# A change to a kernel

A Trainium2 kernel in Tile. Each change is traced through the code before it is run; then its result is given, and at the end why.

## The inputs

From the reference program:

~~~python
D_MODEL = 1024
BATCH = 1
SEQ = 512
DEPTH = 2
HEAD_DIM = 64
N_A_LAYERS = DEPTH // 2
N_B_LAYERS = DEPTH - N_A_LAYERS
MEM_LEN = 256
MEM_HEADS = 4
MEM_W = MEM_HEADS * HEAD_DIM
RWKV_HEADS = (D_MODEL - MEM_W) // HEAD_DIM
RWKV_W = RWKV_HEADS * HEAD_DIM
DECAY_LORA = 64
AAA_LORA = 64
GATE_LORA = 128
RWKV_SHIFT_W = 3 * RWKV_W + DECAY_LORA + AAA_LORA + GATE_LORA
A_IN_W = RWKV_SHIFT_W + MEM_W
DIL_GROUPS = ((128, 1), (512, 4), (2048, 16))
DIL_GROUP_HEADS = 4
DIL_HEADS = len(DIL_GROUPS) * DIL_GROUP_HEADS
DIL_W = DIL_HEADS * HEAD_DIM
DIL_OUT_W = DIL_GROUP_HEADS * HEAD_DIM
BLOCK = 128
NUM_BUCKETS = 32
MAX_DISTANCE = 2048
D_FF = 2816
NORM_EPS = 1e-6
LNX_EPS = 64e-5
NEG_INF = -1e30
kernel_name = 'yoco_rwkv7_dilated_macaron_hybrid'
~~~

The reference program's inputs, by name, type and shape:

~~~text
x: float32 [1, 512, 1024]
mem: float32 [1, 256, 1024]
ffn_pre_norm: float32 [2, 1024]
ffn_pre_w_in: float32 [2, 1024, 5632]
ffn_pre_w_out: float32 [2, 2816, 1024]
mix_norm: float32 [2, 1024]
ffn_post_norm: float32 [2, 1024]
ffn_post_w_in: float32 [2, 1024, 5632]
ffn_post_w_out: float32 [2, 2816, 1024]
mem_norm: float32 [2, 1024]
mem_w_kv: float32 [2, 1024, 512]
mem_q_norm: float32 [2, 64]
mem_k_norm: float32 [2, 64]
a_w_in: float32 [1, 1024, 2816]
a_shift_mu: float32 [1, 2560]
a_w0: float32 [1, 768]
a_w_up: float32 [1, 64, 768]
a_a0: float32 [1, 768]
a_a_up: float32 [1, 64, 768]
a_g_up: float32 [1, 128, 768]
a_kk_scale: float32 [1, 768]
a_k_a: float32 [1, 768]
a_r_k: float32 [1, 12, 64]
a_lnx_g: float32 [1, 768]
a_lnx_b: float32 [1, 768]
a_w_out: float32 [1, 1024, 1024]
b_w_q: float32 [1, 1024, 1024]
b_q_norm: float32 [1, 64]
b_w_out: float32 [1, 512, 1024]
kv_norm: float32 [1024]
kv_w: float32 [1024, 1536]
kv_k_norm: float32 [64]
rel_bias: float32 [32, 12]
~~~

## The kernel

This version passes the check below. Parts that the changes do not touch are left out, as marked.

~~~python
# ... lines 1 to 5 stand in the diff
from concourse import mybir
from concourse._compat import with_exitstack
F32 = mybir.dt.float32
F32R = mybir.dt.float32r
AF = mybir.ActivationFunctionType
ALU = mybir.AluOpType
AX = mybir.AxisListType
PSUM = bass.MemoryType.PSUM
P = 128
T = 512
D = 1024
KD = D // P
FF = 2816
NF = FF // P
HD = 64
NPAIR = 6
MEM = 256
C = 64
WB = 4
NCH = T // C
# ... lines 26 to 30 left out
LEVELS = (2, 4, 8, 16, 32)
def t5_buckets(dist):
    dist = np.maximum(np.asarray(dist), 0)
    large = 16 + (
        np.log(np.maximum(dist, 1).astype(np.float32) / np.float32(16.0))
        / np.float32(math.log(128.0))
        * np.float32(16.0)
    ).astype(np.int32)
    return np.where(dist < 16, dist, np.minimum(large, 31))
def constants():
# ... lines 41 to 56 stand in the diff
    for v in range(9):
        if v < 7:
            dist = (3 - v) + DIL * diff
            ok = (dist >= 0) & (dist <= 128)
        elif v == 7:
            dist, ok = DIL * diff, diff >= 0
        else:
            dist, ok = DIL * diff, (diff >= 0) & (diff % 4 == 0)
# ... lines 65 to 71 stand in the diff
    return np.ascontiguousarray(w.reshape(k // P, P, f // P, P).transpose(2, 1, 0, 3))
def swapped(n):
    return np.arange(n).reshape(-1, 2, HD)[:, ::-1].reshape(-1)
def pack(x, mem, ffn_pre_norm, ffn_pre_w_in, ffn_pre_w_out, mix_norm, ffn_post_norm, ffn_post_w_in,
         ffn_post_w_out, mem_norm, mem_w_kv, mem_q_norm, mem_k_norm, a_w_in, a_shift_mu, a_w0, a_w_up,
         a_a0, a_a_up, a_g_up, a_kk_scale, a_k_a, a_r_k, a_lnx_g, a_lnx_b, a_w_out, b_w_q, b_q_norm,
         b_w_out, kv_norm, kv_w, kv_k_norm, rel_bias):
    a = {}
# ... lines 80 to 82 left out
    order = np.concatenate([np.arange(2304, 2560)] + [
        np.concatenate([768 + j * P + np.arange(P), j * P + np.arange(P), 1536 + sw[j * P:(j + 1) * P]])
        for j in range(NPAIR)] + [np.arange(2560, 2816)])
# ... lines 86 to 92 left out
    a["wa_out"] = tiles_of(a_w_out[0][np.concatenate([sw, np.arange(768, 1024)])])
    a["wb_q"] = tiles_of(b_w_q[0])
    a["wb_out"] = tiles_of(b_w_out[0][np.r_[256:512, 0:256]])
    a["w_kv"] = tiles_of(kv_w)
    a["lo_up"] = np.concatenate([a_w_up[0], a_a_up[0]], 0)
    a["g_up"] = a_g_up[0][:, sw]
    a["rel"] = rel_bias
    vec = []
    def col(v):
        vec.append(np.asarray(v).reshape(-1, P))
        return sum(x.shape[0] for x in vec) - vec[-1].shape[0]
    at = {}
    for l in range(2):
        at[f"g{l}0"], at[f"g{l}m"], at[f"g{l}1"] = col(ffn_pre_norm[l]), col(mix_norm[l]), col(ffn_post_norm[l])
        at[f"gmem{l}"] = col(mem_norm[l])
        at[f"mq{l}"], at[f"mk{l}"] = col(np.tile(mem_q_norm[l], 2)), col(np.tile(mem_k_norm[l], 2))
    at["gkv"] = col(kv_norm)
    at["kvk"], at["bq"] = col(np.tile(kv_k_norm, 2)), col(np.tile(b_q_norm[0], 2))
    at["mu"] = col(a_shift_mu[0][order[:2560]])
    at["w0"], at["a0"], at["kks"], at["ka"] = col(a_w0[0]), col(a_a0[0]), col(a_kk_scale[0]), col(a_k_a[0])
    at["rk"] = col(a_r_k[0].reshape(-1))
    at["lg"], at["lb"] = col(a_lnx_g[0][sw]), col(a_lnx_b[0][sw])
    a["vec"] = np.concatenate(vec, 0).T
    a["cst"], a["hot"], a["neg"] = constants()
    return {k: np.ascontiguousarray(v) for k, v in a.items()}, at
BANKS = {"mm": 2, "sc": 4, "py": 2}
def chunks(t):
    return t.rearrange("p (c u) -> p c u", u=C)
def blocks(t):
    return t.rearrange("p (b c) u -> p b c u", c=2)
# ... lines 123 to 129 stand in the diff
    def __init__(self, net, gain, square=True, n=T, pool=None, tags=("uh", "ul"), sums="vector", place=None, later=False):
        self.net, self.gain, self.square, self.n, self.place = net, gain, square, n, place
        self.pool, self.tags = pool or net.xp, tags
        self.parts, self.acc = [], None
        self.sums, self.later, self.left = getattr(net.nc, sums), later, []
    def add(self, x):
        net, nc, n = self.net, self.net.nc, self.n
        j = len(self.parts)
        if self.place:
            h, l = self.place(j)
        else:
            h, l = (self.pool.tile([P, n], F32R, tag=t, bufs=KD, name=net.nm(t)) for t in self.tags)
        net.split_into(h, l, x, net.v(self.gain, j))
        self.parts.append((h, l))
        if self.square:
            self.left.append(x)
            if not self.later:
                self.squares()
    def squares(self):
        net, nc = self.net, self.net.nc
        for x in self.left:
            sq = net.xp.tile([P, T], F32, tag="sq", bufs=3, name=net.nm("sq"))[:, :self.n]
            nc.scalar.activation(sq, x, AF.Square)
            if self.acc is not None:
                self.sums.tensor_tensor(sq, sq, self.acc, op=ALU.add)
            self.acc = sq
        self.left = []
    def rstd(self, ps):
        net, nc, n = self.net, self.net.nc, self.n
        nc.tensor.matmul(ps[:, :n], net.ones, self.acc, start=True, stop=True)
        r = net.xp.tile([P, T], F32, tag="rstd", bufs=2, name=net.nm("rstd"))[:, :n]
        nc.scalar.activation(r, ps[:, :n], AF.Sqrt, bias=net.eps, scale=1.0 / D)
        nc.vector.reciprocal(r, r)
        return r
WAIT, FREE = "wait", "free"
class Meter:
    def __init__(self):
        self.clock = dict(tensor=0.0, vector=0.0, scalar=0.0, gpsimd=0.0)
# ... lines 168 to 173 stand in the diff
            n *= s
        psum = ins[0].tensor.name in self.banks
        if engine == "tensor":
# ... lines 177 to 183 stand in the diff
            return 0.1 + n * (0.0022 if op.startswith("tensor_tensor") else 0.001)
        if op == "reciprocal":
            return 0.07 + n * 0.0063
        fast = op in ("tensor_scalar", "tensor_copy") and not psum
        return 0.07 + 0.06 * extra + n * (0.00052 if fast else 0.00104)
    def note(self, engine, op, args, kw):
        aps = [a for a in list(args) + list(kw.values()) if isinstance(a, bass.AP)]
        out, ins = aps[0], aps[1:]
# ... lines 192 to 195 left out
        end = start + self.cost(engine, op, out, ins, sum(a.shape[-1] == 1 for a in ins))
# ... lines 197 to 202 left out
    def follow(self, slots, n, tile):
        slots.append(tile.tensor.name)
# ... lines 205 to 207 left out
class Engine:
    def __init__(self, meter, name, real):
        self._meter, self._name, self._real = meter, name, real
# ... lines 211 to 218 left out
class Core:
    def __init__(self, nc):
        self.meter = Meter()
        self.sync = nc.sync
        for n in self.meter.clock:
            setattr(self, n, Engine(self.meter, n, getattr(nc, n)))
def weave(meter, strands):
    live = [[0.0, None, s] for s in strands]
    for x in live:
        x[0] = meter.clock["tensor"]
    while live:
        now = meter.clock["tensor"]
# ... lines 231 to 236 left out
        meter.end = max(now, cur[0])
# ... lines 238 to 244 left out
        elif said is WAIT:
            cur[0] = meter.end
def until(test):
    if not test():
        yield test
def run(gen):
    for _ in gen:
        pass
class Net:
    def __init__(self, tc, ctx, ap, at):
        self.tc, self.nc, self.ap, self.at = tc, Core(tc.nc), ap, at
        self.meter = self.nc.meter
        self.cp = ctx.enter_context(tc.tile_pool(name="const", bufs=1))
        self.wp = ctx.enter_context(tc.tile_pool(name="weights", bufs=2))
# ... lines 259 to 262 left out
    def nm(self, s):
        self.n += 1
        return f"{s}_{self.n}"
    def take(self, pool, shape, dtype, tag, bufs):
        t = pool.tile(shape, dtype, tag=tag, bufs=bufs, name=self.nm(tag))
        if pool.space == PSUM:
            self.meter.banks.add(t.tensor.name)
        self.meter.follow(self.slots.setdefault((id(pool), tag), []), bufs, t)
        return t
    def load_vectors(self):
        nc = self.nc
        self.vec = self.cp.tile(list(self.ap["vec"].shape), F32, name="vec")
        nc.sync.dma_start(self.vec, self.ap["vec"])
# ... lines 276 to 282 left out
    def load_constants(self):
        nc = self.nc
        width = self.ap["cst"].shape[1]
# ... lines 286 to 288 left out
        for n, w in zip(CONST_N, CONST_W):
            setattr(self, n, t[:, off:off + w])
            off += w
    def v(self, name, j=0):
        c = self.at[name] + j
        return self.vec[:, c:c + 1]
    def weight(self, src):
        nc = self.nc
        nb = src.shape[1]
# ... lines 298 to 302 left out
        lo = self.take(self.wp, [P, WB, P], F32R, "wlo", 4)[:, :nb]
        nc.scalar.activation(hi, raw, AF.Copy)
        self.split += 1
        eng = nc.vector if self.split % 2 and not self.busy_vector else nc.gpsimd
        eng.tensor_tensor(lo, raw, hi.bitcast(F32), op=ALU.subtract)
        return hi, lo
    busy_vector = False
    ready = ()
    def dense(self, jobs, mov, side=1):
        nk = jobs[0][1].shape[1]
        for c in range(0, nk, WB):
            for g in range(0, len(jobs), side):
                two = [(ps, *self.weight(src[:, c:min(c + WB, nk)])) for ps, src in jobs[g:g + side]]
                for k in range(c, min(c + WB, nk)):
                    xh, xl = mov[k]
                    first, last = k == 0, k == nk - 1
# ... lines 319 to 323 left out
    def split_into(self, hi, lo, src, gain=None):
# ... lines 325 to 331 left out
    def add_state(self, old, j, ps, nexts, dst, scale=None, permute=False, x=None):
# ... lines 333 to 345 left out
    def ffn(self, xin, which, u, nexts, dst, permute=False, before=(), within=None, after=None):
        nc, tc = self.nc, self.tc
        w1, w2 = self.ap[f"w1_{which}"], self.ap[f"w2_{which}"]
        with ExitStack() as ctx:
            hp = ctx.enter_context(tc.tile_pool(name=self.nm("ffn"), bufs=2, reuse_waits="tile"))
            pp = ctx.enter_context(tc.tile_pool(name=self.nm("ffnps"), bufs=8, space=PSUM, reuse_waits="tile"))
            def bank():
                return self.take(pp, [P, T], F32, "fps", 8)
            h = []
            lead = [(bank(), bank()) for _ in range(2)]
            run(self.dense([(b, w1[m + i * NF]) for m in range(2) for i, b in enumerate(lead[m])], u.parts, 2))
            r = u.rstd(bank())
            for m in range(NF):
# ... lines 359 to 370 left out
                gs = hp.tile([P, T], F32, tag="gs", name=self.nm("gs"))
                nc.vector.tensor_tensor(gs, g, r, op=ALU.mult)
                nc.scalar.activation(gs, gs, AF.Silu)
                hm = hp.tile([P, T], F32, tag="hm", name=self.nm("hm"))
                nc.vector.tensor_tensor(hm, up, gs, op=ALU.mult)
                hh = hp.tile([P, T], F32R, tag="hh", bufs=NF, name=self.nm("hh"))
                hl = hp.tile([P, T], F32R, tag="hl", bufs=NF, name=self.nm("hl"))
                self.split_into(hh, hl, hm)
                h.append((hh, hl))
            for j in range(KD):
                ps = bank()
                old = self.xp.tile([P, T], F32, tag="xin", bufs=2, name=self.nm("xin"))
# ... lines 383 to 388 left out
    def memory_operand(self, layer, tmp, bank, place, to):
        nc = self.nc
        u = Operand(self, f"gmem{layer}", n=MEM, place=place)
        for j in range(KD):
            x = tmp()
            nc.sync.dma_start(x, self.ap["memT"][:, j])
            u.add(x)
            yield WAIT
        to.append(u)
        for _ in range(8):
            yield FREE
        to.append(u.rstd(bank("sc")))
    def memory_kv(self, layer, tmp, bank, operand, out):
        nc = self.nc
        u, r, w = *operand, self.ap[f"wmem_{layer}"]
        kh, vt = out
        tiles = [bank("mm")[:, :MEM] for _ in range(4)]
        for j in (0, 2):
            yield from self.dense([(tiles[j], w[j]), (tiles[j + 1], w[j + 1])], u.parts)
        for j, ps in enumerate(tiles):
            t = tmp()
            nc.vector.tensor_tensor(t, ps, r, op=ALU.mult)
            if j < 2:
                yield from self.head_norm(kh[:, j], t, self.v(f"mk{layer}"), tmp, bank, MEM)
            else:
                yield WAIT
                tp = bank("sc")[:, :MEM]
                for b in range(2):
                    nc.tensor.transpose(tp[:, b * P:(b + 1) * P], t[:, b * P:(b + 1) * P], self.ident)
                nc.scalar.activation(vt[:, :, (j - 2) * P:(j - 1) * P], tp.rearrange("p (b u) -> p b u", u=P), AF.Copy)
                yield FREE
    def head_norm(self, out, t, gain, tmp, bank, n):
# ... lines 421 to 424 left out
        ps = bank("sc")[:, :n]
        nc.tensor.matmul(ps, self.same, sq, start=True, stop=True)
        nc.scalar.activation(sq, ps, AF.Sqrt, bias=self.eps, scale=1.0 / HD)
        yield WAIT
        yield from self.invert(sq)
        nc.vector.scalar_tensor_tensor(out, t, gain, sq, op0=ALU.mult, op1=ALU.mult)
        yield WAIT
    def invert(self, t):
        for c in range(0, t.shape[-1], P):
            self.nc.vector.reciprocal(t[:, c:c + P], t[:, c:c + P])
            yield WAIT
    def memory_attention(self, e, qn, kv, pool, bank, outs):
        nc = self.nc
        kh, vt = kv
        for j in range(2):
            yield from until(lambda: j in qn)
            rows = own(e)
            for h in range(2):
                lg = bank("sc", (P, 2, MEM))
                for i in range(2):
                    b = 2 * h + i
                    nc.tensor.matmul(lg[:, i], qn[j][rows, b * P:(b + 1) * P], kh[rows, j], start=True, stop=True,
                                     skip_group_check=True)
                mx = pool.tile([P, 2], F32, tag="mx", bufs=4, name=self.nm("mx"))
                sm = pool.tile([P, 2], F32, tag="sm", bufs=4, name=self.nm("sm"))
                nc.vector.tensor_reduce(mx, lg, axis=AX.X, op=ALU.max)
                nc.vector.tensor_scalar(mx, mx, -0.125, None, op0=ALU.mult)
                pr = self.big(*self.probs, (P, 2, MEM))
                for i in range(2):
                    nc.scalar.activation(pr[:, i], lg[:, i], AF.Exp, bias=mx[:, i:i + 1], scale=0.125,
# ... lines 455 to 457 left out
                for i in range(2):
                    nc.vector.tensor_scalar(pr[:, i], pr[:, i], sm[:, i:i + 1], None, op0=ALU.mult)
                yield WAIT
                pt = bank("sc", (P, 2, MEM))
                for k in range(2):
                    for i in range(2):
                        nc.tensor.transpose(pt[:, k, i * P:(i + 1) * P], pr[:, i, k * P:(k + 1) * P], self.ident)
                ptb = self.tmp().rearrange("p (k u) -> p k u", k=2)
                nc.scalar.activation(ptb, pt, AF.Copy)
                yield WAIT
                po = bank("sc")[:, :MEM]
                for k in range(2):
                    nc.tensor.matmul(po[rows], vt[:, k, j * P + e * HD:j * P + (e + 1) * HD], ptb[:, k],
                                     start=k == 0, stop=k == 1, skip_group_check=True)
                nc.scalar.activation(outs[j][rows, h * MEM:(h + 1) * MEM], po[rows], AF.Copy)
                yield FREE
    def mixer_a(self, xin, u, kv, mid, nexts, dst, after):
        nc, tc = self.nc, self.tc
        w = self.ap["wa_in"]
        with ExitStack() as ctx:
            pool = ctx.enter_context(tc.tile_pool(name="mixa", bufs=1, reuse_waits="tile"))
            pp = ctx.enter_context(tc.tile_pool(name="psa", bufs=2, space=PSUM, reuse_waits="tile"))
            def bank(tag, shape=(P, T)):
                return self.take(pp, list(shape), F32, tag, BANKS[tag])
            self.bank, self.pool, self.tmps, self.probs = bank, pool, 8, ("krv", 6)
# ... lines 483 to 496 stand in the diff
                if b is None:
                    nc.vector.tensor_scalar(t, src, m, None, op0=ALU.mult)
                else:
                    nc.vector.tensor_scalar(t, src, m, b, op0=ALU.mult, op1=ALU.add)
                return t
            self.cols = dict(hw0=derived("w0", 0.5), ha0=derived("a0", 0.5), nkks=derived("kks", -1.0),
                             hka=derived("ka", 0.5), oka=derived("ka", -0.5, 1.0))
            om = [self.big("y", 8) for _ in range(2)]
# ... lines 505 to 510 stand in the diff
            ys = []
            def shifted(ps, m, out):
                p = pool.tile([P, T + 1], F32, tag="pshift", bufs=2, name=self.nm("p"))
                nc.gpsimd.memset(p[:, 0:1], 0.0)
                nc.vector.tensor_tensor(p[:, 1:], ps, rr[0], op=ALU.mult)
                d = self.tmp()
                nc.gpsimd.tensor_tensor(d, p[:, :T], p[:, 1:], op=ALU.subtract)
                nc.vector.scalar_tensor_tensor(out, d, self.v("mu", m), p[:, 1:], op0=ALU.mult, op1=ALU.add)
            def projections():
                ps = [bank("mm"), bank("mm")]
                for i, step in enumerate(self.dense([(ps[0], w[0]), (ps[1], w[1])], u.parts, 2)):
                    if i == 4:
                        rr.append(u.rstd(bank("sc")))
                    yield step
                shifted(ps[0], 0, self.lo)
                nc.scalar.activation(self.lo[:HD], self.lo[:HD], AF.Tanh)
                shifted(ps[1], 1, self.gl)
                nc.scalar.activation(self.gl, self.gl, AF.Tanh, scale=0.5)
                nc.vector.tensor_scalar(self.gl, self.gl, 0.5, 0.5, op0=ALU.mult, op1=ALU.add)
                for j in range(NPAIR):
                    yield from until(lambda: j < 2 or self.made[j - 2])
                    self.lora[j] = pool.tile([P, 2, P], F32, tag="lora", bufs=3, name=self.nm("lora"))
                    nc.sync.dma_start(self.lora[j][:, 0], self.ap["lo_up"][:, j * P:(j + 1) * P])
                    nc.sync.dma_start(self.lora[j][:, 1], self.ap["g_up"][:, j * P:(j + 1) * P])
                    tiles = []
                    for i in range(3):
                        ps = bank("mm")
                        yield from self.dense([(ps, w[2 + 3 * j + i])], u.parts)
                        t = self.big("krv", 6)
                        shifted(ps, 2 + 3 * j + i, t)
                        tiles.append(t)
                    self.krv[j] = tiles
                for i in range(2):
                    ps = bank("mm")
                    yield from self.dense([(ps, w[20 + i])], u.parts)
                    nc.vector.tensor_tensor(om[i], ps, rr[0], op=ALU.mult)
                    q.append(om[i])
            qn = {}
            def memory(e):
                yield from until(lambda: len(q) > e)
                yield from self.head_norm(om[e], q[e], self.v("mq0"), self.tmp, bank, T)
                qn[e] = om[e]
                yield from until(lambda: self.made[NPAIR - 1])
                yield from self.memory_attention(e, qn, kv, pool, bank, om)
            def spare():
                return tuple(self.xp.tile([P, T], F32R, tag=t, bufs=KD, name=self.nm(t)) for t in ("uh", "ul"))
            def prepare():
# ... lines 558 to 567 stand in the diff
                    y = self.big("y", 8)
                    yield from self.rwkv_finish(j, y)
                    ys.append(y)
            def first_pass():
                yield from until(lambda: len(ys) >= NPAIR - 1)
                parts = [spare() for _ in ys[:NPAIR - 1]]
                for p, y in zip(parts, ys):
                    self.split_into(*p, y)
                    yield WAIT
                yield from self.project_out(xin, parts, 0, "wa_out", bank, [], mid)
            self.busy_vector = True
            weave(self.meter, [finish(), scan(0), scan(1), prepare(), memory(0), memory(1), projections(), first_pass()])
            pairs = [self.big("AR", 2, (P, 2, T), F32R) for _ in range(2)]
            parts = [(t[:, 0], t[:, 1]) for t in pairs] + [tuple(self.big("krv", 6, dtype=F32R) for _ in range(2))]
            for p, y in zip(parts, (ys[5], om[0], om[1])):
                self.split_into(*p, y)
            run(self.project_out(mid, parts, 5, "wa_out", bank, nexts, dst, ("py", "mm", "sc", "sc"), 4, ys + om))
            self.busy_vector = False
            after()
    def big(self, tag, bufs=1, shape=(P, T), dtype=F32):
        return self.take(self.pool, list(shape), dtype, tag, bufs)
    def tmp(self):
        return self.big("tmp", self.tmps)
    def turned(self, src):
        ps = self.bank("sc", (P, 4, P))
        for b in range(4):
            self.nc.tensor.transpose(ps[:, b], src(b), self.ident)
        return ps
    def rwkv_prepare(self, j):
        nc = self.nc
        vec, gp, act, pe = nc.vector, nc.gpsimd, nc.scalar, nc.tensor
# ... lines 599 to 612 stand in the diff
        sq = self.tmp()
        act.activation(sq, k, AF.Square, scale=col["nkks"])
        L = self.tmp()
        vec.tensor_tensor_scan(L, self.reset, lw, 0.0, op0=ALU.mult, op1=ALU.add)
        yield WAIT
        E = self.big("E", 2, (P, NCH, C + 1))
        gp.memset(E[:, :, 0:1], 1.0)
        act.activation(E[:, :, 1:], chunks(L), AF.Exp)
        yield WAIT
        Ei = self.tmp()
        act.activation(Ei, L, AF.Exp, scale=-1.0)
        ss = self.bank("sc")
        pe.matmul(ss, self.same, sq, start=True, stop=True)
# ... lines 626 to 628 left out
        vec.tensor_scalar(inv, inv, 1e-12, None, op0=ALU.max)
        yield from self.invert(inv)
        kk = inv
        vec.scalar_tensor_tensor(kk, k, col["nkks"], inv, op0=ALU.mult, op1=ALU.mult)
        yield WAIT
        AR = self.big("AR", 2, (P, 4, 2, P))
        gp.tensor_tensor(half(AR[:, :, 0, :]), half(kk.rearrange("p (b u) -> p b u", u=P)), blocks(E[:, :, 0:C]),
                         op=ALU.mult)
        b2 = self.tmp()
        vec.scalar_tensor_tensor(b2, ta, 1.0, kk, op0=ALU.add, op1=ALU.mult)
        yield WAIT
        beta = self.big("beta")
        vec.scalar_tensor_tensor(beta, b2, -0.5, Ei, op0=ALU.mult, op1=ALU.mult)
        yield WAIT
        vec.tensor_scalar(ta, ta, col["hka"], col["oka"], op0=ALU.mult, op1=ALU.add)
        gp.tensor_tensor(half(AR[:, :, 1, :]), half(r.rearrange("p (b u) -> p b u", u=P)), blocks(E[:, :, 1:]),
                         op=ALU.mult)
        yield WAIT
        k2 = ta
        vec.tensor_tensor(k2, k, ta, op=ALU.mult)
        yield WAIT
        kappa = self.big("kappa")
        gp.tensor_tensor(kappa, k2, Ei, op=ALU.mult)
        rk = b2
        vec.scalar_tensor_tensor(rk, r, self.v("rk", j), k2, op0=ALU.mult, op1=ALU.mult)
        yield WAIT
        ps = self.turned(lambda b: v[:, b * P:(b + 1) * P])
        vt = self.big("vt", 2, (P, 4, P))
        act.activation(vt, ps, AF.Copy)
        yield WAIT
        bon = self.bank("sc")
        pe.matmul(bon, self.other, rk, start=True, stop=True)
        bv = self.big("bv", 2)
# ... lines 662 to 792 stand in the diff
        vec.scalar_tensor_tensor(y0, mean, -1.0 / HD, y0, op0=ALU.mult, op1=ALU.add)
        sq = self.tmp()
        act.activation(sq, y0, AF.Square)
        yield WAIT
        var = self.bank("sc")
        pe.matmul(var, self.same, sq, start=True, stop=True)
        act.activation(sq, var, AF.Sqrt, bias=self.epsx, scale=1.0 / HD)
        yield WAIT
        yield from self.invert(sq)
        vec.scalar_tensor_tensor(y0, y0, self.v("lg", j), sq, op0=ALU.mult, op1=ALU.mult)
        yield WAIT
        vec.scalar_tensor_tensor(y0, y0, self.v("lb", j), bv, op0=ALU.add, op1=ALU.add)
        g = self.bank("sc")
        pe.matmul(g, self.lora[j][:, 1], self.gl, start=True, stop=True)
        yield WAIT
        vec.tensor_tensor(y, g, y0, op=ALU.mult)
        yield WAIT
    def project_out(self, xin, parts, first, wname, bank, nexts, dst, tags=("mm",), ahead=1, room=()):
        w, olds = self.ap[wname], []
        for j in range(0, KD, 2):
            while len(olds) < min(j + 2 * ahead, KD):
                olds.append(self.tmp())
                self.nc.sync.dma_start(olds[-1], xin[:, len(olds) - 1])
            ps = [bank(tags[j // 2 % len(tags)]) for _ in range(2)]
            yield from self.dense([(ps[i], w[j + i][:, first:first + len(parts)]) for i in range(2)], parts)
            for i in range(2):
                self.add_state(olds[j + i], j + i, ps[i], nexts, dst, x=room[j + i] if room else None)
    def reload(self, operand, src):
        for j in range(KD):
            x = self.xp.tile([P, T], F32, tag="xin", bufs=2, name=self.nm("xin"))
            self.nc.sync.dma_start(x, src[:, j])
            operand.add(x)
            yield FREE
    def bias_rows(self, rows, dst, pool, bank):
# ... lines 827 to 830 left out
        for c in range(0, n, T):
            w = min(T, n - c)
            hot = pool.tile([32, T], F32, tag="hot", bufs=2, name=self.nm("hot"))[:, :w]
            nc.sync.dma_start(hot, self.ap["hot"][:, c:c + w])
            neg = pool.tile([12, T], F32, tag="neg", bufs=2, name=self.nm("neg"))[:, :w]
            nc.sync.dma_start(neg, self.ap["neg"][:, c:c + w])
            yield FREE
            ps = bank("sc")[:12, :w]
            nc.tensor.matmul(ps, rel, hot, start=True, stop=True)
            nc.vector.tensor_tensor(neg, neg, ps, op=ALU.add)
            nc.sync.dma_start(rows[:, c:c + w], neg)
            yield FREE
        for h, v, n in [x for j in range(4) for x in ((j, 0, 7), (4 + j, 7, 1), (8 + j, 8, 1))]:
            nc.sync.dma_start(dst[:, h % 4, v * 256:(v + n) * 256],
                              rows[h:h + 1, v * 256:(v + n) * 256].broadcast_to([P, n * 256]))
    def mixer_b(self, xin, u, rkv, ukv, kv, bdram, mid, nexts, dst, after):
        nc, tc = self.nc, self.tc
        wq, wkv = self.ap["wb_q"], self.ap["w_kv"]
        with ExitStack() as ctx:
            pool = ctx.enter_context(tc.tile_pool(name="mixb", bufs=1, reuse_waits="tile"))
            pp = ctx.enter_context(tc.tile_pool(name="psb", bufs=2, space=PSUM, reuse_waits="tile"))
            def bank(tag, shape=(P, T)):
                return self.take(pp, list(shape), F32, tag, BANKS[tag])
# ... lines 854 to 860 left out
            nc.vector.tensor_scalar(gain, self.v("bq"), 0.125, None, op0=ALU.mult)
            kh = pool.tile([P, 6, T], F32, name="kh")
            vt = pool.tile([P, 4, 768], F32, name="vt")
            q = [pool.tile([P, T], F32, name=self.nm("qn")) for _ in range(8)]
            om = [pool.tile([P, T], F32, name=self.nm("yb")) for _ in range(4)]
            rr = []
            done = set()
            def project(kind, m):
                ps = bank("mm")
                src, par = (wq[m], u.parts) if kind == "q" else (wkv[m + 6 * (kind == "v")], ukv.parts)
                for i, step in enumerate(self.dense([(ps, src)], par)):
                    if i == 4 and not rr:
                        rr.append(u.rstd(bank("sc")))
                    yield step
                t = q[m] if kind == "q" and m >= 6 else self.tmp()
                nc.vector.tensor_tensor(t, ps, rr[0] if kind == "q" else rkv, op=ALU.mult)
                later.append((kind, m, t))
            later = []
            def projections():
                for s in range(2):
                    for kind in "qkv":
                        for m in (s, 2 + s, 4 + s):
                            yield from until(lambda: len(later) < 3)
                            yield from project(kind, m)
                    if s == 0:
                        for m in (6, 7):
                            yield from project("q", m)
            def settle():
                n = 0
                while n < 20:
                    yield from until(lambda: later)
                    kind, m, t = later.pop(0)
                    n += 1
                    if kind == "v":
                        yield WAIT
                        ps = self.turned(lambda b: t[:, b * P:(b + 1) * P])
                        nc.scalar.activation(vt[:, :, m * P:(m + 1) * P], ps, AF.Copy)
                        yield WAIT
                    elif kind == "k":
                        yield from self.head_norm(kh[:, m], t, self.v("kvk"), self.tmp, bank, T)
                    elif m < 6:
                        yield from self.head_norm(q[m], t, gain, self.tmp, bank, T)
                    done.add((kind, m))
            def dilated(par):
                for unit in range(par, 16, 3):
                    j, t = unit // 4, unit % 4
                    yield from until(lambda: all((k, 2 * g + j // 2) in done for k in "kvq" for g in range(3)))
                    rows = own(j % 2)
                    if True:
                        qs = slice(t * P, (t + 1) * P)
                        ps0 = bank("sc")
                        nc.tensor.matmul(ps0, q[j // 2][rows, qs], kh[rows, j // 2], start=True, stop=True)
                        ps1 = bank("sc", (P, 2, P))
                        for g in range(2):
                            m = 2 * (g + 1) + j // 2
                            nc.tensor.matmul(ps1[:, g], q[m][rows, qs], kh[rows, m, qs], start=True, stop=True,
                                             skip_group_check=True)
                        s = pool.tile([P, 6, P], F32, tag="prob", bufs=3, name=self.nm("prob"))
# ... lines 919 to 933 left out
                        pt = pool.tile([P, 6, P], F32, tag="probT", bufs=2, name=self.nm("probT"))
# ... lines 935 to 957 left out
            def operands(ks):
                out = []
                for k in ks:
                    out.append(tuple(ukv.pool.tile([P, T], F32R, tag=t, bufs=KD, name=self.nm(t)) for t in ukv.tags))
# ... lines 962 to 971 left out
def trunk(tc, at, ap, out):
    nc = tc.nc
    with ExitStack() as ctx:
# ... lines 975 to 982 left out
        with tc.tile_pool(name="first", bufs=1, reuse_waits="tile") as pool:
# ... lines 984 to 1006 left out
        pool, kv, before, after = memory(0)
# ... lines 1008 to 1013 left out
        pool, kv, before, after = memory(1)
        with pool as p:
# ... lines 1016 to 1019 left out
            with tc.tile_pool(name="shared", bufs=1, reuse_waits="tile") as pool:
# ... lines 1021 to 1025 left out
def kernel(**inputs):
    import concourse.bacc as bacc
    from concourse.bass_utils import run_bass_kernel_spmd
    arrays, at = pack(**{k: np.asarray(v) for k, v in inputs.items()})
# ... lines 1030 to 1038 left out
~~~

## The check

Each version is built for the chip and then run in the instruction-level simulator with its race detector on. The run must end, and the outputs must be finite and agree with the reference within bounds. A version can fail by a data race, a semaphore race, a deadlock, NaN or inf, wrong values, a read of memory that it has not written, or a refusal by the build. The simulator fills memory that was never written with NaN and refuses most reads of bytes that still belong to an earlier tile. Tile gives a tile its slot at its first write; tiles of one tag take their slots in the order in which the code first writes them, while other ready work may be reordered; a deadlock over slots is found when the kernel is built.

## Change 1, to the kernel above

~~~diff
--- before.py
+++ after.py
@@ -1,5 +1,5 @@
 import math
-from contextlib import ExitStack
+from contextlib import ExitStack, contextmanager
 import numpy as np
 import concourse.bass as bass
 import concourse.tile as tile
@@ -41,16 +41,14 @@
     f = np.float32
     i = np.arange(P)
     same = (i[:, None] // HD == i[None, :] // HD).astype(f)
-    s, t = i[:, None], i[None, :]
-    chunk = s // C == t // C
-    strict, incl = (chunk & (s < t)).astype(f), (chunk & (s <= t)).astype(f)
-    lvl = []
+    ident = np.eye(P, dtype=f)
+    cols = [ident, same, 1.0 - same, np.ones((P, P), f)]
+    s, t = np.arange(C)[:, None], np.arange(C)[None, :]
+    pairs = [s < t, s <= t, (s // 2 == t // 2) & (s % 2 == 0) & (t % 2 == 1)]
     for b in LEVELS:
-        lvl.append(((s // (2 * b) == t // (2 * b)) & (s // b % 2 == 1) & (t // b % 2 == 0)).astype(f))
-    first = ((s // 2 == t // 2) & (s % 2 == 0) & (t % 2 == 1)).astype(f)
-    ident = np.eye(P, dtype=f)
-    stack = np.concatenate([np.eye(HD, dtype=f)] * 2, 0)
-    cols = [ident, same, 1.0 - same, np.ones((P, P), f), strict, incl, first, *lvl, stack]
+        pairs.append((s // (2 * b) == t // (2 * b)) & (s // b % 2 == 1) & (t // b % 2 == 0))
+    pairs.append(s == t)
+    cols += [np.concatenate([m.astype(f)] * 2, 0) for m in pairs]
     hot, neg = np.zeros((32, 9, 256), f), np.full((12, 9, 256), NEG, f)
     m = np.arange(255)
     diff = 127 - m
@@ -65,7 +63,7 @@
         hot[t5_buckets(dist)[ok], v, m[ok]] = 1.0
         neg[:, v, m[ok]] = 0.0
     return np.concatenate(cols, 1), hot.reshape(32, 9 * 256), neg.reshape(12, 9 * 256)
-CONST_W = [P, P, P, P, 2 * P, P, *([P] * len(LEVELS)), HD]
+CONST_W = [P, P, P, P, 2 * C, C, *([C] * len(LEVELS)), C]
 CONST_N = ["ident", "same", "other", "ones", "mprod", "first", *[f"lvl{b}" for b in LEVELS], "stack"]
 def tiles_of(w):
     k, f = w.shape
@@ -123,7 +121,7 @@
 def half(t):
     return t.rearrange("p b (c u) -> p b c u", u=C)
 def wide(t):
-    return t.unsqueeze(1).broadcast_to([P, 4, P])
+    return t.unsqueeze(1).broadcast_to([P, NCH, C])
 def own(e):
     return slice(e * HD, (e + 1) * HD)
 class Operand:
@@ -168,6 +166,7 @@
         self.written, self.read = {}, {}
         self.end = 0.0
         self.banks = set()
+        self.ways, self.small = 1, False
     def cost(self, engine, op, out, ins, extra):
         n = 1
         for s in (ins[0] if op == "tensor_reduce" else out).shape[1:]:
@@ -177,7 +176,9 @@
             if op == "transpose":
                 return n * 0.00083 + 0.003
             passes = 4 if ins[1].dtype == F32 else 1
-            return max(n * passes * 0.000417 * (0.6 if out.shape[0] < P else 1), 0.055) + 0.003
+            small = self.ways > 1
+            turn, self.small = 0.1 * (small != self.small), small
+            return turn + max(n * passes * 0.000417, 0.105) / self.ways + 0.003
         if engine == "scalar":
             return (0.05 if psum else 0.09) + 0.08 * extra + n * 0.00083
         if engine == "gpsimd":
@@ -483,14 +484,6 @@
             self.reset = pool.tile([P, T], F32, name="reset")
             nc.gpsimd.memset(self.reset, 1.0)
             nc.gpsimd.memset(self.reset.rearrange("p (c u) -> p c u", u=C)[:, :, 0:1], 0.0)
-            self.tok = {}
-            for n in ("beta", "kappa"):
-                self.tok[n] = pool.tile([P, 4, 2, P], F32, name=f"{n}tok")
-                nc.gpsimd.memset(self.tok[n], 0.0)
-            self.products = [[pool.tile([P, 4, 2, P], F32, name=self.nm("prod")) for _ in range(2)] for _ in range(2)]
-            for two in self.products:
-                for t in two:
-                    nc.gpsimd.memset(t, 0.0)
             def derived(name, m, b=None):
                 t = pool.tile([P, NPAIR], F32, name=self.nm(name))
                 src = self.vec[:, self.at[name]:self.at[name] + NPAIR]
@@ -505,6 +498,7 @@
             self.lo, self.gl = pool.tile([P, T], F32, name="lo"), pool.tile([P, T], F32, name="gl")
             q, rr = [], []
             self.lora = {}
+            self.shared = False
             self.krv = [None] * NPAIR
             self.made = [None] * NPAIR
             self.solved = {}
@@ -558,10 +552,10 @@
                 for j in range(NPAIR):
                     yield from until(lambda: self.krv[j] and (j < 2 or len(ys) > j - 2))
                     yield from self.rwkv_prepare(j)
-            def scan(e):
-                for j in range(NPAIR):
+            def scan(par):
+                for j in range(par, NPAIR, 2):
                     yield from until(lambda: self.made[j])
-                    yield from self.rwkv_solve(j, e)
+                    yield from self.rwkv_solve(j)
             def finish():
                 for j in range(NPAIR):
                     yield from until(lambda: self.made[j])
@@ -599,14 +593,13 @@
         col = {n: t[:, j:j + 1] for n, t in self.cols.items()}
         k, r, v = self.krv[j]
         lora = self.lora[j]
-        zw = self.bank("sc")
-        pe.matmul(zw, lora[:HD, 0], self.lo[:HD], start=True, stop=True)
+        zw, za = self.bank("sc"), self.bank("sc")
+        with self.packed(2):
+            pe.matmul(zw, lora[:HD, 0], self.lo[:HD], start=True, stop=True)
+            pe.matmul(za, lora[HD:, 0], self.lo[HD:], start=True, stop=True)
         lw = self.tmp()
         act.activation(lw, zw, AF.Tanh, bias=col["hw0"], scale=0.5)
         vec.tensor_scalar(lw, lw, -0.5 * DECAY, -0.5 * DECAY, op0=ALU.mult, op1=ALU.add)
-        yield WAIT
-        za = self.bank("sc")
-        pe.matmul(za, lora[HD:, 0], self.lo[HD:], start=True, stop=True)
         ta = self.tmp()
         act.activation(ta, za, AF.Tanh, bias=col["ha0"], scale=0.5)
         yield WAIT
@@ -662,131 +655,152 @@
         vec.tensor_tensor(bv, bon, v, op=ALU.mult)
         yield WAIT
         self.made[j] = dict(E=E, AR=AR, beta=beta, kappa=kappa, vt=vt, bv=bv)
-    def rwkv_solve(self, j, e):
+    def rwkv_solve(self, j):
         nc = self.nc
         vec, gp, act, pe = nc.vector, nc.gpsimd, nc.scalar, nc.tensor
         d = self.made[j]
         AR, beta, kappa, vt = d["AR"], d["beta"], d["kappa"], d["vt"]
-        mine, vals = own(e), own(1 - e)
-        MA, MB = self.products[e]
-        for b0 in (0, 2):
-            ps = self.bank("sc", (P, 2, 2, 2, C))
-            for b in range(2):
-                for q, t in enumerate((beta, kappa)):
+        spots = [(e, b, c) for e in range(2) for b in range(4) for c in range(2)]
+        mask = self.mprod.rearrange("p (q u) -> p q u", q=2).unsqueeze(1).broadcast_to([P, 4, 2, C])
+        M = []
+        for t, name in ((beta, "mb"), (kappa, "mk")):
+            ps = [self.bank("sc", (P, 4, 2, C)) for _ in range(2)]
+            with self.packed(4):
+                for b in range(4):
                     for c in range(2):
-                        at = (b0 + b) * P + c * C
-                        pe.matmul(ps[own(c), b, q], t[mine, at:at + C], AR[mine, b0 + b, :, own(c)], start=True,
-                                  stop=True, skip_group_check=True)
+                        for e in range(2):
+                            at = b * P + c * C
+                            pe.matmul(ps[e][own(c), b], t[own(e), at:at + C], AR[own(e), b, :, own(c)], start=True,
+                                      stop=True, skip_group_check=True)
+            m = self.big(name, 2, (P, 2, 4, 2, C))
+            for e in range(2):
+                vec.tensor_tensor(m[:, e], ps[e], mask, op=ALU.mult)
+            M.append(m)
             yield FREE
-            for i, m in enumerate((MA, MB)):
-                for c in range(2):
-                    mask = self.mprod[own(c), i * P + c * C:i * P + (c + 1) * C]
-                    vec.tensor_tensor(m[own(c), b0:b0 + 2, :, own(c)], ps[own(c), :, :, i],
-                                      mask.unsqueeze(1).unsqueeze(1).broadcast_to([C, 2, 2, C]), op=ALU.mult)
+        yield WAIT
+        Ab = M[0][:, :, :, 0].rearrange("p e b u -> p (e b) u")
+        TT = self.big("TT", 2, (P, 8, C))
+        gp.tensor_tensor(TT, Ab, wide(self.first), op=ALU.mult)
+        gp.tensor_tensor(TT, TT, wide(self.stack), op=ALU.add)
+        turned = {}
+        for n in ("beta", "kappa"):
+            ps = self.turned(lambda b: d[n][:, b * P:(b + 1) * P])
+            turned[n] = self.big(f"{n}tok", 2, (P, 4, P))
+            act.activation(turned[n], ps, AF.Copy)
             yield FREE
         yield WAIT
-        ps = self.bank("sc", (P, 4, P))
-        for b in range(4):
-            pe.transpose(ps[:, b, :HD], AR[mine, b, 0], self.ident[mine, mine])
-        SA = self.big("SA", 2, (P, 4, P))
-        act.activation(SA[:, :, mine], ps[:, :, :HD], AF.Copy)
-        TT = self.big("TT", 2, (P, 4, P))
-        gp.tensor_tensor(TT, MA[:, :, 0], wide(self.first), op=ALU.mult)
-        gp.tensor_tensor(TT, TT, wide(self.ident), op=ALU.add)
-        yield WAIT
         for lv in LEVELS:
-            tn = self.big("tx", 3, (P, 4, P))
+            tn = self.big("tx", 3, (P, 8, C))
             vec.transpose(tn.rearrange("p b u -> p (b u)"), TT.rearrange("p b u -> p (b u)"))
             yield WAIT
-            ps = self.bank("sc", (P, 4, P))
-            for b in range(4):
-                pe.matmul(ps[:, b], MA[:, b, 0], tn[:, b], start=True, stop=True, skip_group_check=True)
-            X = self.big("tx", 3, (P, 4, P))
+            ps = self.bank("sc", (P, 8, C))
+            with self.packed(2):
+                for e, b, c in spots:
+                    i = 4 * e + b
+                    pe.matmul(ps[own(c), i], M[0][own(c), e, b, 0], tn[own(c), i], start=True, stop=True,
+                              skip_group_check=True)
+            X = self.big("tx", 3, (P, 8, C))
             vec.tensor_tensor(X, ps, wide(getattr(self, f"lvl{lv}")), op=ALU.mult)
             yield WAIT
-            ps = self.bank("sc", (P, 4, P))
-            for b in range(4):
-                pe.matmul(ps[:, b], X[:, b], TT[:, b], start=True, stop=True, skip_group_check=True)
+            ps = self.bank("sc", (P, 8, C))
+            with self.packed(2):
+                for e, b, c in spots:
+                    i = 4 * e + b
+                    pe.matmul(ps[own(c), i], X[own(c), i], TT[own(c), i], start=True, stop=True, skip_group_check=True)
             vec.tensor_tensor(TT, TT, ps, op=ALU.add)
             yield WAIT
-        ps = self.bank("sc", (P, 4, P))
-        for b in range(4):
-            pe.matmul(ps[:, b, :HD], MA[:, b, 1], vt[:, b, vals], start=True, stop=True, skip_group_check=True)
-        act.activation(SA[:, :, vals], ps[:, :, :HD], AF.Copy)
-        yield WAIT
-        ps = self.bank("sc", (P, 4, P))
-        for b in range(4):
-            pe.matmul(ps[:, b], TT[:, b], SA[:, b], start=True, stop=True, skip_group_check=True)
-        wu = self.big("WU", 2, (P, 4, P))
-        act.activation(wu, ps, AF.Copy)
-        yield WAIT
-        self.solved[j, e] = wu, MB
+        yield from until(lambda: not self.shared)
+        self.shared = True
+        SA = self.big("SA", 1, (P, 2, 4, P))
+        ps = self.turned(lambda b: AR[:, b, 0])
+        act.activation(SA[:, :, :, :C].rearrange("p e b u -> p b e u"), ps.rearrange("p b (e u) -> p b e u", e=2),
+                       AF.Copy)
+        ps = self.bank("sc", (P, 8, C))
+        with self.packed(2):
+            for e, b, c in spots:
+                pe.matmul(ps[own(c), 4 * e + b], M[1][own(c), e, b, 0], vt[own(c), b, own(1 - e)], start=True, stop=True,
+                          skip_group_check=True)
+        act.activation(SA[:, :, :, C:], ps.rearrange("p (e b) u -> p e b u", e=2), AF.Copy)
+        yield WAIT
+        self.shared = False
+        wu = self.big("WU", 2, (P, 2, 4, P))
+        ps = [self.bank("sc", (P, 4, P)) for _ in range(2)]
+        with self.packed(2):
+            for e, b, c in spots:
+                pe.matmul(ps[e][own(c), b], TT[own(c), 4 * e + b], SA[own(c), e, b], start=True, stop=True,
+                          skip_group_check=True)
+        for e in range(2):
+            act.activation(wu[:, e], ps[e], AF.Copy)
+        yield WAIT
+        self.solved[j] = wu, M, turned
+    @contextmanager
+    def packed(self, ways):
+        self.meter.ways = ways
+        yield
+        self.meter.ways = 1
     def rwkv_finish(self, j, y):
         nc = self.nc
         vec, gp, act, pe = nc.vector, nc.gpsimd, nc.scalar, nc.tensor
         d = self.made[j]
         E, AR, vt, bv = d["E"], d["AR"], d["vt"], d["bv"]
-        for n in ("beta", "kappa"):
-            ps = self.turned(lambda b: d[n][:, b * P:(b + 1) * P])
-            for c in range(2):
-                act.activation(self.tok[n][c * C:(c + 1) * C, :, c], ps[c * C:(c + 1) * C], AF.Copy)
+        yield from until(lambda: j in self.solved)
+        wu, (Mb, Mk), tok = self.solved[j]
+        tb, tk = tok["beta"], tok["kappa"]
+        spots = [(b, c, e) for b in range(4) for c in range(2) for e in range(2)]
+        kg = [self.bank("sc", (P, 2, 4, C)) for _ in range(2)]
+        with self.packed(4):
+            for b, c, e in spots:
+                pe.matmul(kg[c][own(e), 0, b], wu[own(c), e, b, :C], Mb[own(c), e, b, 1], start=b == 0, stop=False,
+                          skip_group_check=True)
+            for b, c, e in spots:
+                if 0 < 2 * b + c < NCH - 1:
+                    pe.matmul(kg[c][own(e), 1, b], wu[own(c), e, b, :C], tb[own(c), b, own(e)], start=False,
+                              stop=b == 3, skip_group_check=True)
+        pt = self.big("pt", 1, (P, 2, 4, C))
+        G = self.big("G", 1, (P, 2, 4, C))
+        for c in range(2):
+            vec.tensor_tensor(pt[:, c], kg[c][:, 0], AR[:, :, 1, own(c)], op=ALU.add)
+            vec.tensor_tensor(G[:, c, 1 - c:4 - c], kg[c][:, 1, 1 - c:4 - c],
+                              self.stack.unsqueeze(1).broadcast_to([P, 3, C]), op=ALU.add)
+        yield FREE
+        py = [self.bank("py", (P, 2, 4, C)) for _ in range(2)]
+        with self.packed(4):
+            for b, c, e in spots:
+                pe.matmul(py[c][own(1 - e), 0, b], wu[own(c), e, b, C:], Mb[own(c), e, b, 1], start=b == 0, stop=False,
+                          skip_group_check=True)
+            for b, c, e in spots:
+                pe.matmul(py[c][own(1 - e), 0, b], vt[own(c), b, own(1 - e)], Mk[own(c), e, b, 1], start=False,
+                          stop=False, skip_group_check=True)
+            for b, c, e in spots[::-1]:
+                if 2 * b + c < NCH - 1:
+                    pe.matmul(py[c][own(e), 1, b], tb[own(c), b, own(e)], wu[own(c), e, b, C:], start=False, stop=False,
+                              skip_group_check=True)
+                    pe.matmul(py[c][own(e), 1, b], tk[own(c), b, own(e)], vt[own(c), b, own(1 - e)], start=False,
+                              stop=False, skip_group_check=True)
+        H = self.big("H", 1, (P, NCH, C))
+        def readout(i):
+            b, c = divmod(i, 2)
+            for e in range(2):
+                pe.matmul(py[c][own(1 - e), 0, b], H[own(e), i], pt[own(e), c, b], start=False, stop=i >= NCH - 2,
+                          skip_group_check=True)
+        for i in range(1, NCH):
+            b, c = divmod(i - 1, 2)
+            act.activation(H[:, i], py[c][:, 1, b], AF.Copy, scale=E[:, i - 1, C:])
             yield WAIT
-        tb, tk = self.tok["beta"], self.tok["kappa"]
-        yield from until(lambda: (j, 0) in self.solved)
-        py, G = [None] * 2, [None] * 2
-        pt = self.big("pt")
-        G = self.big("G", 1, (P, NCH, HD))
-        H = self.big("H", 1, (P, NCH, HD))
-        for e in range(2):
-            yield from until(lambda: (j, e) in self.solved)
-            wu, MB = self.solved[j, e]
-            mine, vals = own(e), own(1 - e)
-            ps = self.bank("py")
-            py[e] = ps
-            for b in range(4):
-                pe.matmul(ps[:, b * P:(b + 1) * P], wu[:, b], MB[:, b, 0], start=b == 0, stop=False,
-                          skip_group_check=True)
-            vec.tensor_tensor(pt[mine].rearrange("p (b u) -> p b u", u=P),
-                              ps[mine].rearrange("p (b u) -> p b u", u=P), AR[mine, :, 1], op=ALU.add)
-            yield FREE
-            for b in range(4):
-                pe.matmul(ps[vals, b * P:(b + 1) * P], vt[:, b, vals], MB[:, b, 1], start=False, stop=False,
-                          skip_group_check=True)
-            yield FREE
-            gps = self.bank("sc", (P, NCH, HD))
-            for b in range(4):
-                pe.matmul(gps[mine, 2 * b:2 * b + 2], wu[:, b, mine], tb[:, b, :, mine], start=True, stop=True,
-                          skip_group_check=True)
-            vec.tensor_tensor(G[mine, :NCH - 1], gps[mine, :NCH - 1],
-                              self.stack[mine].unsqueeze(1).broadcast_to([HD, NCH - 1, HD]), op=ALU.add)
-            yield FREE
-            z = ps[mine].rearrange("p (c u) -> p c u", u=HD)
-            for c in range(NCH - 1):
-                pe.matmul(z[:, c], tb[:, c // 2, c % 2, mine], wu[:, c // 2, vals], start=c == 0, stop=False,
-                          skip_group_check=True)
-                pe.matmul(z[:, c], tk[:, c // 2, c % 2, mine], vt[:, c // 2, vals], start=False, stop=False,
-                          skip_group_check=True)
-                if c % 3 == 2:
-                    yield FREE
-        yield WAIT
-        for c in range(1, NCH + 1):
-            for e in range(2):
-                mine, vals = own(e), own(1 - e)
-                z = py[e][mine].rearrange("p (c u) -> p c u", u=HD)
-                if 1 < c < NCH:
-                    pe.matmul(z[:, c - 1], G[mine, c - 1], H[mine, c - 1], start=False, stop=False,
-                              skip_group_check=True)
-                if c < NCH:
-                    act.activation(H[mine, c], z[:, c - 1], AF.Copy, scale=E[mine, c - 1, C:])
-            for e in range(2):
-                mine, vals = own(e), own(1 - e)
-                if c > 1:
-                    pe.matmul(py[e][vals, (c - 1) * C:c * C], H[mine, c - 1], pt[mine, (c - 1) * C:c * C],
-                              start=False, stop=c == NCH, skip_group_check=True)
+            b, c = divmod(i, 2)
+            with self.packed(4):
+                if i > 1:
+                    readout(i - 1)
+                if i < NCH - 1:
+                    for e in range(2):
+                        pe.matmul(py[c][own(e), 1, b], G[own(e), c, b], H[own(e), i], start=False, stop=i >= NCH - 3,
+                                  skip_group_check=True)
+                if i == NCH - 1:
+                    readout(i)
             yield WAIT
         y0 = self.tmp()
-        for e in range(2):
-            act.activation(y0[own(1 - e)], py[e][own(1 - e)], AF.Copy)
+        for c in range(2):
+            act.activation(y0.rearrange("p (b c u) -> p b c u", c=2, u=C)[:, :, c], py[c][:, 0], AF.Copy)
         yield WAIT
         mean = self.bank("sc")
         pe.matmul(mean, self.same, y0, start=True, stop=True)
~~~

### Trace

1. Hunks in order.
 - Import of `contextmanager`.
 - `constants()`: pair masks become 64×64, stacked twice over the partitions. `CONST_W` becomes 4 × 128, then 2C, C, 5 × C, C.
 - `wide`: broadcast to [P, 8, 64].
 - `Meter`: `ways`, `small` and a new matmul cost.
 - `mixer_a`: `tok` and `products` with their memsets go; `self.shared` comes.
 - `scan(par)`: each strand takes every second pair j, both heads.
 - `rwkv_prepare`: `zw` and `za` both from tag "sc", issued together.
 - `rwkv_solve`: tags mb, mk, TT, betatok, kappatok (2 each), tx (3), SA (1), WU (2); "sc" banks.
 - `packed`: a meter setting only.
 - `rwkv_finish`: kg (two "sc"), py (two "py"), pt, G, H; chunk parity c now picks the bank.

2. Constants. `pairs` holds s<t, s<=t, first, five levels and s==t, which is 9 × 64 = 576 columns. The widths after the four full ones are 128+64+320+64 = 576. The order matches `CONST_N`, with `stack` last as a 64×64 identity on each half. `mprod` viewed as q=2 gives strict, then inclusive.

3. Products. `ps[e][own(c), b]` takes 64×(2,64) from `AR[own(e), b, :, own(c)]`. The tile (P,4,2,64) is 512 fp32, exactly one bank. Do different row tiles meet in one bank? The row tile is e and the bank is e, so no. Every matmul has `start=True` and no sum spans two of them, so cleared bits hurt nothing. The mask multiply reads one PSUM input and fills all of `m[:, e]`. Thus M[0] is beta with A and R, and M[1] is kappa with A and R; the old MA/MB roles map to index 0 and index 1.

4. Inverse. `Ab` has e stride 512 and b stride 128, so (e b) merges. TT = A·first + identity. The Vector transpose works on 32×32 blocks only. Before level 32, TT is block diagonal in blocks of at most 32, and the new [P, 8, 64] layout keeps each diagonal block in place, so it is a true transpose of the chunk. Spot (e=1, b=3, c=1) writes `ps[64:128, 7]` from rows 64:128 of both operands, so operand partitions agree.

5. Can those matmuls collide? Row tile 0 writes partitions 0–63 and row tile 1 writes 64–127 of the same bank. The Trainium skill's PSUM page quotes a vendor rule against different row tiles in one bank at the same time, while its measured error is for one bank × quadrant. The quadrants are disjoint here. This stays a residual risk about the detector's granularity, not a shown fault.

6. SA and WU. `turned` of `AR[:, b, 0]` gives tokens × (e, key); the rearranged copy fills `SA[..., :C]`. The kappa·A product with `vt[own(c), b, own(1 - e)]` fills `SA[..., C:]`. All columns are written before WU reads them. SA has one slot: can the second strand take it early? `self.shared = False` comes after the yield, but the WU matmuls follow without another yield, so all of SA's readers are traced before another strand proceeds.

7. Accumulation bits in kg. For c=0, e=0, b=0, `start=True` clears bank kg[0] on partitions 0–63; e=1 clears the rest. Trips b=1..3 and region 1 land on clear bits and overwrite. Region 1 is written where 0 < 2b+c < 7: b=1,2,3 for c=0 and b=0,1,2 for c=1. The read `1 - c:4 - c` gives exactly 1:4 and 0:3. The later use `G[own(e), c, b]` for i=1..6 stays in that set.

8. Bits in py. The first loop starts at b=0 on `own(1 - e)` for both heads, clearing all quadrants of both banks before any region-1 write. Region 1 then gets tb (overwrite) and tk (add), for 2b+c from 6 down to 0. The slot (c=1, b=3) is never written; H reads only i-1 = 0..6, so it is never read. H[:, 0] is neither written nor read: readouts run for i=1..7.

9. Row tiles in py. Prefill in bank c uses row tile c. Later `G(i)` uses row e into `own(e)` and `readout` uses row e into `own(1 - e)`, so one quadrant sees both row tiles. What separates them?
 - i=1: G(1) writes bank 1 and needs H[1], which waits for the last prefill writes (0,0,1) and (0,0,0) in bank 0. The reversed order puts these after every bank-1 prefill. Matmuls start and complete in program order, so bank 1 is quiet.
 - i=2: the activation reads bank 1 after G(1). readout(1) writes bank 1 afterwards, and Tile orders a ScalarE/TensorE pair in one bank of a tensor. G(2) goes to bank 0.
 - i=3: G(3) writes bank 1 after readout(1). It needs H[3], hence G(2), issued behind readout(1).
 - i=7: readout(6) is in bank 0, behind H[7]'s read of G(6). readout(7) is in bank 1, where readout(5) used the same row-to-column mapping.
 In every trip a ScalarE read stands between the opposing row tiles; within one readout the two quadrants differ.

10. Values. z[i] adds G[i]ᵀH[i] before `H[:, i + 1]` scales it by E's last column of chunk i. Readout adds Hᵀpt into `own(1 - e)`, the value rows. `y0` takes `py[c][:, 0]` over (b, u), covering all 512 columns. The swapped value order equals the old `vals`.

11. zw and za: row tiles 0 and 1, separate banks, each read before a yield. kg, product and WU pairs are likewise read before the next yield, so no "sc" slot of theirs is held over another strand's turn.

12. Pool slots. made[j] implies j-1 finished outputs, so finish(j-2) and solve(j-2) are done and the scan strand of that parity is free. mb, mk, tok, WU and TT with two slots suffice. On tx, each strand holds one tile across a yield, at most two live. beta and kappa have one slot: prepare(j+1) must not queue past them before solve(j) reads them. Their last readers moved from finish(j) to early in solve(j), ahead of roughly a dozen steps of prepare. The weaving lines are left out, so this is not fully closed.

13. Removed memsets. They zeroed cross-chunk halves. No new matmul contracts over 128 partitions of M, tok, TT or WU, as all use own(c), so nothing unwritten is read. The removed `yield WAIT` carried no hardware wait.

14. Space per partition: 8+16 KiB go; mb/mk add 16, tok 8, WU 4; SA is equal at 4; the constants shrink by 2 KiB if wholly resident. Net is about +2 KiB. The total cannot be formed.

15. Weighing: no certain fault was found. The riskiest access is G(i)/readout(i) into one py bank from opposing row tiles, closed by `act.activation(H[:, i], py[c][:, 1, b], ...)` between them. Remaining doubts are the row-tile rule for one bank, slot order for beta/kappa, and space. The forecast is a pass.

Verdict before the run: it passes the check (chance of passing: 79 in 100).

### Result

The version passed the check. It also gave the right result on a Trainium2 chip.

## Why change 1 passed

A near version failed with a data race:

~~~text
PsumBankConflict: PSUM bank conflict (core 0): PE WRITE(py_905_4192) and the earlier PE WRITE(py_905_4192) both use PSUM bank 7, partitions 0-31, and nothing orders them: the earlier instruction is PE instruction #2349 and engine PE is only synchronized with PE instructions through #2347. PSUM collision: two Tensor Engine matmuls from different row tiles (stationary operands at SBUF partitions 64 and 0, tiling mode 64x64) write the same PSUM bank quadrant (partitions 0-63 and 0-63) without ordering. The PE array runs different row tiles of one tiling mode concurrently; on trn2 this is NRT error 1004 (PSUM_COLLISION) at 4 or more fp32 columns per matmul and silently wrong sums at 1-2 columns. [cut]
~~~

From that version to this one:

~~~diff
--- before.py
+++ after.py
@@ -790,10 +790,10 @@
             b, c = divmod(i, 2)
             with self.packed(4):
+                if i > 1:
+                    readout(i - 1)
                 if i < NCH - 1:
                     for e in range(2):
                         pe.matmul(py[c][own(e), 1, b], G[own(e), c, b], H[own(e), i], start=False, stop=i >= NCH - 3,
                                   skip_group_check=True)
-                if i > 1:
-                    readout(i - 1)
                 if i == NCH - 1:
                     readout(i)
~~~

The place most easily broken is the pair `readout` and `G` in one `py` bank. `readout(i)` writes `own(1 - e)` and the `G` matmul writes `own(e)`, both from row tile `e`, so opposite row tiles meet on the same partitions. The deciding rule is in the Trainium skill's PSUM page and in the message: different row tiles of one tiling mode must not write one bank and quadrant unordered.

Here `readout(i - 1)` is issued before G(i). On trip 3, G(3) needs H[3]. That activation reads G(2), which was issued behind `readout(1)`. The skill's TensorE page says matmuls start and complete in program order, so waiting for G(2) also covers `readout(1)`, the earlier writer of bank `py[1]`.

The near version issued G(2) first. H[3] then covered G(2) only, and G(3) could meet `readout(1)`. The message fits: synchronization reaches #2347 (likely the second matmul of G), the earlier write is #2349 (likely `readout`, e=1, rows from 64, onto partitions 0-63), and the later one comes from row 0, likely G with e=0. The message does not print the trip, so trip 3 is likely only. The near version on a chip: not run.

The trace in hindsight. Step 9 decided it, at "hence G(2), issued behind readout(1)". Step 15 is false in "closed by `act.activation(H[:, i], py[c][:, 1, b], ...)` between them": the near version has that activation between them too and races. What closes the pair is `readout(i - 1)` standing before G(i). The sums in steps 2, 7, 8 and 14 recount correctly, including the net 2 KiB.

The result settles the doubts on space and on slot order for `beta` and `kappa`. Step 12 rested on weaving lines left out. Step 5's doubt is settled for the checker; on the chip this kernel gave the right result, which does not prove the general rule for disjoint quadrants.

To carry over. When small matmuls from different row tiles write the same PSUM bank and quadrant, find which matmul the next cross-engine wait covers, and check that the opposing row tile's write was issued before that matmul.
